# A change to a kernel

A Trainium2 kernel in raw Bass. Each change is traced through the code before it is run; then its result is given, and at the end why.

## The inputs

From the reference program:

~~~python
D_MODEL = 1024
BATCH = 1
SEQ = 256
DEPTH = 2
CHUNK = 128
A_GROUPS = 4
A_GROUP_DIM = 128
A_WIDTH = A_GROUPS * A_GROUP_DIM
B_HEADS = 4
B_HEAD_DIM = 128
B_WIDTH = B_HEADS * B_HEAD_DIM
B_ROT = B_HEAD_DIM // 4
IDX_HEADS = 4
IDX_DIM = 64
IDX_ROT = IDX_DIM // 4
TOPK_MAX = 256
Q_BLOCK = 128
C_WIDTH = 512
CONV_WIDTH = 3
N_BRANCH = 3
D_IN = 2 * A_WIDTH + 3 * B_WIDTH + IDX_HEADS * IDX_DIM + IDX_DIM + IDX_HEADS + 3 * C_WIDTH + N_BRANCH * D_MODEL
N_GROUPS = 4
EXP_PER_GROUP = 8
N_EXPERTS = N_GROUPS * EXP_PER_GROUP
TOP_K_EXP = 2
D_FF_EXPERT = 512
MOE_BLOCK = 128
ROPE_THETA = 500000.0
EPS = 1e-6
NEG = -1e30
kernel_name = "hybrid_gmlp_dsa_shortconv_hiermoe"
_drawn_inputs = setup_inputs
def setup_inputs(seed: int = 0) -> dict:
    key = jax.random.key(seed)
    ks = jax.random.split(key, 20)
    f32 = jnp.float32
    nrm = lambda k, shape, scale: jax.random.normal(k, shape, f32) * scale
    return {
        "x": nrm(ks[0], (BATCH, SEQ, D_MODEL), 1.0),
        "positions": jnp.broadcast_to(jnp.arange(SEQ, dtype=jnp.int32), (BATCH, SEQ)),
        "norm_mix_g": 1.0 + nrm(ks[1], (DEPTH, D_MODEL), 0.02),
        "norm_ffn_g": 1.0 + nrm(ks[2], (DEPTH, D_MODEL), 0.02),
        "norm_final_g": 1.0 + nrm(ks[3], (D_MODEL,), 0.02),
        "w_in": nrm(ks[4], (DEPTH, D_MODEL, D_IN), D_MODEL ** -0.5),
        "gmlp_ws": nrm(ks[5], (DEPTH, A_GROUPS, CHUNK, CHUNK), CHUNK ** -0.5),
        "gmlp_b": 1.0 + nrm(ks[6], (DEPTH, A_GROUPS, CHUNK), 0.02),
        "conv_w": nrm(ks[7], (DEPTH, CONV_WIDTH, C_WIDTH), CONV_WIDTH ** -0.5),
        "w_proj_a": nrm(ks[8], (DEPTH, A_WIDTH, D_MODEL), A_WIDTH ** -0.5),
        "w_proj_b": nrm(ks[9], (DEPTH, B_WIDTH, D_MODEL), B_WIDTH ** -0.5),
        "w_proj_c": nrm(ks[10], (DEPTH, C_WIDTH, D_MODEL), C_WIDTH ** -0.5),
        "w_out": nrm(ks[11], (DEPTH, D_MODEL, D_MODEL), D_MODEL ** -0.5),
        "router_group_w": nrm(ks[12], (DEPTH, D_MODEL, N_GROUPS), D_MODEL ** -0.5),
        "router_group_b": nrm(ks[13], (DEPTH, N_GROUPS), 0.01),
        "router_expert_w": nrm(ks[14], (DEPTH, D_MODEL, N_EXPERTS), D_MODEL ** -0.5),
        "router_expert_b": nrm(ks[15], (DEPTH, N_EXPERTS), 0.01),
        "expert_w_gate": nrm(ks[16], (DEPTH, N_EXPERTS, D_MODEL, D_FF_EXPERT), D_MODEL ** -0.5),
        "expert_w_up": nrm(ks[17], (DEPTH, N_EXPERTS, D_MODEL, D_FF_EXPERT), D_MODEL ** -0.5),
        "expert_w_down": nrm(ks[18], (DEPTH, N_EXPERTS, D_FF_EXPERT, D_MODEL), D_FF_EXPERT ** -0.5),
    }
def setup_inputs(seed=0):
    import zlib
    import numpy as np
    out = dict(_drawn_inputs(seed))
    spreads = {}
    factors = {'norm_final_g': 3.0, 'gmlp_b': 3.575, 'router_group_b': 6.879, 'router_expert_b': 5.078}
    for name, (base, spread) in spreads.items():
        noise = np.random.default_rng([zlib.crc32(name.encode()), seed]).standard_normal(out[name].shape)
        drawn = base * np.exp(spread * noise) if base else spread * noise
        out[name] = __import__('jax').numpy.asarray(drawn.astype(out[name].dtype))
    for name, factor in factors.items():
        out[name] = (out[name] * factor).astype(out[name].dtype)
    return out
~~~

## The kernel

This version passes the check below. Parts that the changes do not touch are left out, as marked.

~~~python
from contextlib import ExitStack
import numpy as np
import concourse.bass as bass
from concourse import mybir
P = 128
ALU = mybir.AluOpType
ACT = mybir.ActivationFunctionType
AX = mybir.AxisListType
F32 = mybir.dt.float32
F32R = mybir.dt.float32r
I32 = mybir.dt.int32
U32 = mybir.dt.uint32
# ... lines 13 to 21 left out
def build_trunk(nc, x_in, positions, norm_mix_g, norm_ffn_g, norm_final_g, w_in, gmlp_ws, gmlp_b, conv_w,
                w_proj_a, w_proj_b, w_proj_c, w_out, router_group_w, router_group_b,
                router_expert_w, router_expert_b, expert_w_gate, expert_w_up, expert_w_down, out):
    _, S, D = x_in.shape
    DEPTH, _, D_IN = w_in.shape
    NT = S // P
    KC = D // P
# ... lines 29 to 36 left out
    NE = router_expert_w.shape[2]
# ... lines 38 to 40 left out
    BLK = 64
    QB = P // BLK
    TURNED = P + 2 * 2 * QB
    MAIN_PAIRS = NE // QB
    OVER_BLOCKS = (2 * S) // BLK
    TAB_BLOCKS = OVER_BLOCKS + QB
    MAX_PAIRS = MAIN_PAIRS + OVER_BLOCKS // QB
    assert (S, D, NT, KC, FC) == (256, 1024, 2, 8, 4) and TOPK % 8 == 0 and TOPK <= P
# ... lines 49 to 52 left out
    C_U, C_VA = 0, WB
    C_Q, C_K, C_V = 2 * WB, 3 * WB, 4 * WB
    C_QI = 5 * WB
    N_IDX = IH * IDIM + IDIM + IH
    C_CB = C_QI + N_IDX
# ... lines 58 to 64 stand in the diff
    BRANCHES = (1, 2, 0)
    def gate_of(branch, half):
        return "gate", branch, half
    def proj_of(branch, half):
        return "proj", branch, half
# ... lines 70 to 75 left out
    RESULT = {step: n for n, step in enumerate(STEPS)}
# ... lines 77 to 84 left out
    USES += [(out_of(half), part) for part in range(2) for half in range(2)]
    USE = {use: i for i, use in enumerate(USES)}
    MIX_SLOTS = len(USES)
    HALF_USES = [i for i, (step, part) in enumerate(USES) if part == 0 and (token_major(step) or step in (out_of(0), out_of(1)))]
    PAIR_SLOTS = 6 * QB
    STAGES = 6
# ... lines 91 to 100 left out
    RAW_USES = [sum(1 for i in range(MIX_SLOTS) if raw_slot(i) == s) for s in range(SLOTS)]
    MAIN_SLOTS = MAIN_PAIRS * PAIR_SLOTS
    LOADS = [sum(1 for n in range(MAIN_SLOTS) if n % SLOTS == s) for s in range(SLOTS)]
    def pair_slot(i, p):
        return (i * PAIR_SLOTS + p) % SLOTS
    LAST = MAIN_PAIRS - 1
    OVER_SLOTS = [pair_slot(LAST, p) for p in range(PAIR_SLOTS)]
    assert len(set(OVER_SLOTS)) == PAIR_SLOTS
    def words_of(i):
        return 4 * N_IDX if USES[i][0] == G_QI else SLOT
    DVE_MIX = 121
    TRIG_READY = 11
    with ExitStack() as ctx:
        place = {}
        def sb(name, shape, dt=F32):
            place[name] = -(-nc.sbuf_base // 32) * 32, shape
            return ctx.enter_context(nc.sbuf_tensor(name, shape, dt))
        def rounded(name):
            offset, shape = place[name]
            return nc.alloc_sbuf_tensor_at(name + "_parts", shape, F32R, offset=offset)
        def psum(name):
            return ctx.enter_context(nc.psum_tensor(name, [P, 2, 512], F32))
# ... lines 123 to 136 stand in the diff
        ybT = sb("ybT", [P, HEADS, S], F32R)
        score_work = sb("score_work", [P, 2 * S])
        sel_mem = sb("sel_mem", [P, 2 * P], F32R)
        selT = sb("selT", [P, NT, P], F32R)[:, :, :]
        ident_w = sb("ident_w", [P, P + NT * 2 * QB], F32R)
        w_sum = sb("w_sum", [P, 2 * NT])
        slot_w = sb("slot_w", [P, 1])[:, :]
        gates = in_ring("gates", GATES_AT, 0, [P, 3, 4, S])
        tmp = in_ring("tmp", GATES_AT + 1, 1024, [P, 1024])
        share1 = in_ring("share1", MERGED_AT, 0, [P, 2048])
        early = [0]
        def early_tile(name, shape, dt=F32):
# ... lines 149 to 152 left out
            assert early[0] <= 3 * SLOT
            return in_ring(name, EARLY_AT, early[0] - words, shape, dt)
# ... lines 155 to 168 left out
        kT = xn[:, 1024:2048].rearrange("p (h s) -> p h s", h=HEADS)
        v_tok = gates[:, 0].rearrange("p m s -> p (m s)").rearrange("p (t n) -> p t n", t=NT)
        pT = gates[:, 1:3].rearrange("p g m s -> p (g m s)")[:, 0:3 * WB].rearrange(
            "p (k h q) -> p k h q", k=3, h=HEADS)
        ws_raw = gates[:, 2].rearrange("p m s -> p (m s)")[:, WB:2 * WB].rearrange("p (h s) -> p h s", h=HEADS)
# ... lines 174 to 180 stand in the diff
        xn_parts = rounded("xn")
        ya_high, yb_low = [xn_parts[:, i * 1024:(i + 1) * 1024].rearrange("p (c s) -> p c s", c=4) for i in range(2)]
        branch_high = (ya_high, ybT, rounded("rel"))
        branch_low = (rounded("uT"), yb_low, rounded("ycT"))
        xT = uT[:, :, :].rearrange("p h s -> p (h s)").rearrange("p (c n) -> p c n", c=KC)
        ybT_plain = nc.alloc_sbuf_tensor_at("ybT_plain", [P, 1024], F32, offset=place["ybT"][0])
# ... lines 187 to 198 stand in the diff
        before_r = sb("before_r", [P, P], F32R)
        ones_r = sb("ones_r", [P, P], F32R)
        causal = sb("causal", [P, S])
        iota = sb("iota", [P, NE])
        slots1 = sb("slots1", [P, BLK])
        thresholds = sb("thresholds", [P, S // BLK - 1])
        rows = sb("rows", [DEPTH * (KC + CONV * 4), P])
        cols = sb("cols", [P, DEPTH * (KC + CONV * 4)])
        g_mix = sb("g_mix", [P, KC])
        w_conv = sb("w_conv", [P, CONV * 4])
        g_ffn_all = sb("g_ffn_all", [P, DEPTH, KC])
        g_ffn = sb("g_ffn", [P, KC])
        rg_all = sb("rg_all", [P, DEPTH, KC, NG])
        re_all = sb("re_all", [P, DEPTH, KC, NE])
        rgb_all = sb("rgb_all", [P, DEPTH, NG])
        reb_all = sb("reb_all", [P, DEPTH, NE])
        r_w = sb("r_w", [P, KC, N_ROUTE])
# ... lines 216 to 245 left out
        NBL = NE + TAB_BLOCKS
        routing = ycT[:, :, :].rearrange("p m s -> p (m s)")
        taken = [0]
        def part(n):
            taken[0] += n
            return routing[:, taken[0] - n:taken[0]]
        elog = part(NT * NE).rearrange("p (t g e) -> p t g e", t=NT, g=NG)
        em = part(NT * NE).rearrange("p (t g e) -> p t g e", t=NT, g=NG)
        oh0 = part(NT * NE).rearrange("p (t e) -> p t e", t=NT)
# ... lines 255 to 266 stand in the diff
        spare = sb("spare", [P, 1])
        npair = sb("npair", [P, OVER_BLOCKS // QB])
        pairs_f = sb("pairs_f", [P, 1])
        pairs_i = sb("pairs_i", [P, DEPTH + 1], I32)
        over_e = sb("over_e", [P, TAB_BLOCKS])
        over_prev = sb("over_prev", [P, TAB_BLOCKS])
        over_i = sb("over_i", [P, TAB_BLOCKS], I32)
        over_r = sb("over_r", [P, TAB_BLOCKS])
        bidx = sb("bidx", [P, TAB_BLOCKS])
        landed = [sem(f"landed{s}") for s in range(SLOTS)]
# ... lines 277 to 288 left out
        pair_freed = sem("pair_freed")
# ... lines 290 to 299 left out
        ybT_ps = sem("ybT_ps")
        wsT_ps = sem("wsT_ps")
        vm_ps = sem("vm_ps")
        route_ps = sem("route_ps")
        rank_ps = sem("rank_ps")
# ... lines 305 to 311 stand in the diff
        hT_act = sem("hT_act")
        high_act = sem("high_act")
        branch_act = sem("branch_act")
        merged_act = sem("merged_act")
        merged_ps = sem("merged_ps")
# ... lines 317 to 330 left out
        y_act = sem("y_act")
# ... lines 332 to 363 left out
        y_dve = sem("y_dve")
        x_added = sem("x_added")
# ... lines 366 to 384 left out
        def sync_program(sp):
            with nc.allow_non_contiguous_dma(reason="256 positions"):
                sp.dma_start(pos_i[:, :], positions.rearrange("a (t p) -> p (a t)", p=P)).then_inc(pos_landed, 16)
            for t in range(NT):
                sp.dma_start(x[:, t, :], x_in[0, t * P:(t + 1) * P, :]).then_inc(x_landed, 16)
            sp.dma_start(rows[0:DEPTH * KC, :], norm_mix_g.rearrange("l (c p) -> (l c) p", p=P)).then_inc(rows_landed, 16)
            sp.dma_start(rows[DEPTH * KC:, :], conv_w.rearrange("l k (c p) -> (l k c) p", p=P)).then_inc(rows_landed, 16)
            for l in range(DEPTH):
                over = over_next if l else 0
                done = over + l * MAIN_PAIRS
                def load(src, s, words, done_sem):
# ... lines 396 to 398 left out
                    sp.dma_start(dst, src).then_inc(done_sem, 16)
                def load_mix(i):
                    if i >= RAWS:
                        wait_used(sp, l, i - RAWS)
                    elif l:
                        sp.wait_ge(pair_freed, ((l - 1) * MAIN_PAIRS + LAST - 1) * STAGES
# ... lines 405 to 418 left out
                def load_part(p, experts, s):
                    k, j = p // QB, p % QB
                    e = experts[j]
                    if k < 4:
                        w = (expert_w_gate, expert_w_up)[k % 2]
                        src = w.rearrange("l e (p c) n -> (l e) p (c n)", c=KC)[
                            bass.ds(e, 1), :, SLOT * (k // 2):SLOT * (k // 2 + 1)]
                    else:
                        src = expert_w_down.rearrange("l e (p c) n -> (l e) p (c n)", c=FC)[
                            bass.ds(e, 1), :, SLOT * (k - 4):SLOT * (k - 3)]
                    load(src.rearrange("e p n -> (e p) n"), s, SLOT, landed[s])
                def load_main(n):
                    i, p = n // PAIR_SLOTS, n % PAIR_SLOTS
                    load_part(p, [l * NE + i * QB + j for j in range(QB)], n % SLOTS)
                def load_ahead(s):
                    if l:
                        sp.wait_ge(pair_freed, done * STAGES)
                    load_main(s)
                for i in range(MIX_SLOTS):
                    load_mix(i)
                    if USES[i] == (G_K, 0) and l:
                        sp.wait_ge(pair_freed, done * STAGES)
                    if USES[i] == (G_CX, 0):
                        sp.dma_start(ws_raw[:, :, :], gmlp_ws.rearrange("l g t s -> l t g s")[
                            l:l + 1].rearrange("l t g s -> t (l g) s")).then_inc(ws_landed, 16)
                        sp.dma_start(bs_all[:, :], gmlp_b.rearrange("l g t -> l (g t)")[
# ... lines 445 to 447 left out
                    if USES[i][1] == 0 and USES[i][0] in [gate_of(b, 1) for b in BRANCHES]:
                        if USES[i][0][1] == BRANCHES[0]:
                            sp.wait_ge(yaT_done, l + 1)
                            sp.wait_ge(pT_ps, l * 2 + 2)
                            sp.wait_ge(dve_out, l * len(on_dve) + 1 + on_dve.index(G_CB))
                        load_ahead(EARLY_AT + BRANCHES.index(USES[i][0][1]))
                def load_raw(i):
                    wait_used(sp, l, i)
                    load_main(raw_slot(i))
                def load_high(i):
                    wait_used(sp, l, i)
                    load_main(high_slot(i))
                load_raw(MIX_SLOTS - 6)
                sp.wait_ge(merged_done, l * 2 + 2)
                load_main(GATES_AT)
                load_main(GATES_AT + 1)
                load_raw(MIX_SLOTS - 5)
                sp.wait_ge(merged_ps, l * 2 + 2)
                load_main(MERGED_AT)
# ... lines 467 to 472 stand in the diff
                        sp.wait_ge(pair_freed, (done + i) * STAGES + p // QB + 1)
                        alone(sp)
                    load_main(n)
                sp.wait_ge(pairs_known, l + 2)
                sp.wait_ge(over_known, l + 1)
                alone(sp)
                over_next = sp.value_load(pairs_i[0:1, bass.ds(l + 1, 1)], min_val=0, max_val=(l + 1) * OVER_BLOCKS // QB)
                end = over_next + (l + 1) * MAIN_PAIRS
                with sp.If(over_next > over):
                    with sp.Fori(0, nc.s_assert_within(over_next - over, 0, OVER_BLOCKS // QB)) as i:
                        experts = [sp.value_load(over_i[0:1, bass.ds(i * QB + j, 1)], min_val=0, max_val=NE - 1)
                                   for j in range(QB)]
                        for p in range(PAIR_SLOTS):
                            if p % QB == 0:
# ... lines 487 to 493 stand in the diff
                sp.dma_start(out[0, t * P:(t + 1) * P, :], xn[:, t * D:(t + 1) * D]).then_inc(out_stored, 16)
            sp.wait_ge(out_stored, 16 * NT)
        def router_loads(act):
            with nc.allow_non_contiguous_dma(reason="a few gains"):
                act.dma_start(g_ffn_all[:, :, :], norm_ffn_g.rearrange("l (p c) -> p l c", c=KC)).then_inc(router_landed, 16)
                act.dma_start(rg_all[:, :, :, :].rearrange("p l c n -> p l (c n)"),
                              router_group_w.rearrange("l (p c) n -> p l (c n)", c=KC)).then_inc(router_landed, 16)
                act.dma_start(re_all[:, :, :, :].rearrange("p l c n -> p l (c n)"),
                              router_expert_w.rearrange("l (p c) n -> p l (c n)", c=KC)).then_inc(router_landed, 16)
                act.dma_start(rgb_all[:, :, :].rearrange("p l n -> p (l n)"),
                              router_group_b.rearrange("(a l) n -> a (l n)", a=1).to_broadcast([P, DEPTH * NG])).then_inc(router_landed, 16)
                act.dma_start(reb_all[:, :, :].rearrange("p l n -> p (l n)"),
                              router_expert_b.rearrange("(a l) n -> a (l n)", a=1).to_broadcast([P, DEPTH * NE])).then_inc(router_landed, 16)
        def pool_program(pool):
# ... lines 508 to 517 left out
            gp.iota(slots1[:, :], pattern=[[1, BLK]], base=1, channel_multiplier=0, allow_small_or_imprecise_dtypes=True)
            gp.iota(iota[:, :], pattern=[[1, NE]], base=0, channel_multiplier=0, allow_small_or_imprecise_dtypes=True)
            gp.iota(bidx[:, :], pattern=[[1, TAB_BLOCKS]], base=0, channel_multiplier=0, allow_small_or_imprecise_dtypes=True)
            gp.iota(thresholds[:, :], pattern=[[BLK, S // BLK - 1]], base=BLK, channel_multiplier=0, allow_small_or_imprecise_dtypes=True)
# ... lines 522 to 528 left out
            for l in range(DEPTH):
# ... lines 530 to 533 left out
        def scalar_program(act):
# ... lines 535 to 541 left out
            for l in range(DEPTH):
                over = over_next if l else 0
                start = over + l * MAIN_PAIRS
                def even_bank(ps, b, dst, gain):
# ... lines 546 to 549 left out
                def mixing_norm():
                    sqrt_table()
                    act.wait_ge(x_landed, 16 * NT)
                    act.wait_ge(x_added, start * 2 + 1)
                    sc.activation(xn[:, 0:D], x[:, 0, :], ACT.Square, accum_out=ss[:, 0:1]).then_inc(ss_act, 1)
# ... lines 555 to 557 left out
                    sc.activation(xn[:, 0:D], x[:, 0, :], ACT.Copy, scale=rstd[:, 0:1]).then_inc(xn_act, 1)
# ... lines 559 to 563 left out
                def router_norm():
                    sqrt_table()
                    act.wait_ge(dve_out, (l + 1) * len(on_dve))
                    sc.activation(xn[:, 0:D], x[:, 0, :], ACT.Square, accum_out=ss[:, 0:1]).then_inc(ss_act, 1)
# ... lines 568 to 578 left out
                def high(*uses):
                    for i in uses:
# ... lines 581 to 583 left out
                        sc.activation(high_and_low(i)[0], mix_slot(i), ACT.Copy).then_inc(high_act, 1)
# ... lines 585 to 587 left out
                def merged_part(half):
                    act.wait_ge(merged_ps, l * 2 + half + 1)
                    sc.activation(merged_high[:, 4 * half:4 * half + 4, :].rearrange("p (b c) s -> p b (c s)", b=2),
                                  (psC, psD)[half][:, :, :], ACT.Copy).then_inc(merged_act, 1)
# ... lines 592 to 596 left out
                ps = result(G_QI)
                sc.activation(idx[:, :, 0:320], ps[:, :, 0:320], ACT.Copy)
                sc.activation(idx[:, :, 384:388], ps[:, :, 320:324], ACT.Copy).then_inc(act_out, 1)
                high(*unit_slots(2))
                sc.activation(q_tok, result(G_Q)[:, :, :], ACT.Copy).then_inc(act_out, 1)
                act.wait_ge(idxT_ps, l + 1)
                sc.activation(qiT[:, :, :], psC[:, 0, :].rearrange("p (a s) -> p a s", a=2), ACT.Copy)
                sc.activation(kiT[:, :], psC[:, 1, 0:S], ACT.Copy).then_inc(idxT_act, 1)
                high(*unit_slots(3))
                sc.activation(k_tok, result(G_K)[:, :, :], ACT.Copy).then_inc(act_out, 1)
# ... lines 607 to 612 left out
                for r in range(2):
                    ins = sc.activation(rel[:, r::2, :], psC[:, r, :].rearrange("p (a s) -> p a s", a=2), ACT.Relu, scale=IDX_SCALE)
                ins.then_inc(rel_act, 1)
                high(unit_slots(4)[1])
                sc.activation(v_tok, result(G_V)[:, :, :], ACT.Copy).then_inc(act_out, 1)
                high(*unit_slots(5))
                act.wait_ge(qT_ps, l + 1)
                sc.activation(qT.rearrange("p (b h) s -> p b (h s)", b=2), psD[:, :, :], ACT.Copy).then_inc(qT_act, 1)
# ... lines 621 to 623 left out
                sc.activation(kT.rearrange("p (b h) s -> p b (h s)", b=2), psC[:, :, :], ACT.Copy).then_inc(kT_act, 1)
# ... lines 625 to 627 left out
                for b, pr, nk in ((0, p0, P), (1, rel, S)):
# ... lines 629 to 637 left out
                sc.activation(pT[:, 0, :, :].rearrange("p h q -> p (h q)"), psD[:, 1, :], ACT.Copy)
                sc.activation(pT[:, 1:3, :, :].rearrange("p k h q -> p k (h q)"), psC[:, :, :], ACT.Copy).then_inc(pT_act, 1)
                high(*unit_slots(10))
                act.wait_ge(ybT_ps, l + 1)
                sc.activation(ybT[:, :, :].rearrange("p (b h) s -> p b (h s)", b=2), psD[:, :, :], ACT.Copy).then_inc(ybT_act, 1)
                act.wait_ge(wsT_ps, l + 1)
                sc.activation(wsT[:, :, :].rearrange("p h s -> p (h s)"), psC[:, 0, :], ACT.Copy).then_inc(wsT_act, 1)
                act.wait_ge(dve_out, l * len(on_dve) + 1 + on_dve.index(G_CB))
                sc.activation(branch_high[2][:, :, :], ycT[:, :, :], ACT.Copy).then_inc(branch_act, 1)
# ... lines 647 to 656 left out
                sc.activation(ya_high, uT[:, :, :], ACT.Copy).then_inc(branch_act, 1)
# ... lines 658 to 661 left out
                    gate(branch, 1)
                    high(*unit_slots(16 + i))
                merged_part(0)
                high(*unit_slots(19))
                merged_part(1)
# ... lines 667 to 673 stand in the diff
                        own = psD[o, 1, P + j:P + j + NT * (TURNED + 2 * QB)].rearrange("p (t n) -> p t n", t=NT)[:, :, 0:2 * QB:QB]
                        sc.activation(w_sum[o, :].rearrange("p (t h) -> p t h", t=NT), own, ACT.Copy, accum_out=slot_w[o, :])
                    sc.activation(selT, psD[:, 1, 0:NT * TURNED].rearrange("p (t n) -> p t n", t=NT)[:, :, 0:P],
                                  ACT.Copy).then_inc(selT_act, 1)
                    act.wait_ge(pair_freed, g * STAGES + 3)
                    sc.activation(silu, psB[:, 0, :], ACT.Silu).then_inc(silu_act, 1)
# ... lines 680 to 697 stand in the diff
        def vector_program(dve):
            v = nc.vector
            count = [0]
            def setup(ins):
# ... lines 702 to 706 left out
            v.memset(total[:, :], 0.0).then_inc(x_added, 1)
# ... lines 708 to 713 left out
            setup(v.tensor_scalar(ang[:, 1], ang[:, 2], 1.0 / TWO_PI, ROUND_MAGIC, ALU.mult, ALU.add))
            setup(v.tensor_scalar(ang[:, 1], ang[:, 1], ROUND_MAGIC, None, ALU.subtract))
            setup(v.scalar_tensor_tensor(ang[:, 2], ang[:, 1], -TWO_PI_HI, ang[:, 2], ALU.mult, ALU.add))
            setup(v.scalar_tensor_tensor(ang[:, 2], ang[:, 1], -TWO_PI_MID, ang[:, 2], ALU.mult, ALU.add))
            setup(v.scalar_tensor_tensor(ang[:, 2], ang[:, 1], -TWO_PI_LO, ang[:, 2], ALU.mult, ALU.add))
# ... lines 719 to 721 left out
            setup(v.tensor_scalar(ang[:, 1], ang[:, 1], -1.0, float(np.pi / 2), ALU.mult, ALU.add))
            assert count[0] == TRIG_READY
# ... lines 724 to 729 left out
            def variance(src, scale, step):
                step(v.tensor_scalar(var[:, :], src, scale, EPS, ALU.mult, ALU.add))
                v.reciprocal(inv[:, :], var[:, :]).then_inc(inv_dve, 1)
            def newton_step(n, step):
# ... lines 734 to 736 left out
                step(v.tensor_scalar(newton[:, :], newton[:, :], -0.5, 1.5, ALU.mult, ALU.add))
                return v.tensor_tensor(rstd[:, :], rstd[:, :], newton[:, :], ALU.mult)
            for l in range(DEPTH):
# ... lines 740 to 746 left out
                def low(*uses):
                    for i in uses:
                        dve.wait_ge(high_act, l * MIX_SLOTS + i + 1)
                        high_part, low_part = high_and_low(i)
                        v.tensor_tensor(low_part, mix_slot(i), high_part, ALU.subtract).then_inc(low_dve, 1)
                def parameters():
                    v.tensor_copy(g_mix[:, :], cols[:, bass.ds(l * KC, KC)]).then_inc(layer_cols, 1)
# ... lines 754 to 764 left out
                def mixing_norm():
# ... lines 766 to 768 left out
                    v.tensor_scalar(xn[:, D:2 * D], x[:, 1, :], rstd[:, 1:2], None, ALU.mult).then_inc(xn_dve, 1)
# ... lines 770 to 871 left out
                ps = result(G_CC)
                v.tensor_tensor(zz, ps[:, :, :].rearrange("p b (m s) -> p b m s", m=2), zz, ALU.mult).then_inc(dve_out, 1)
# ... lines 874 to 884 left out
                ps = result(G_CB)
# ... lines 886 to 889 left out
                v.tensor_tensor(yb_low.rearrange("p (b h) s -> p b (h s)", b=2), psD[:, :, :],
                                ybT[:, :, :].rearrange("p (b h) s -> p b (h s)", b=2), ALU.subtract).then_inc(branch_low_dve, 1)
                dve.wait_ge(branch_act, l * 2 + 1)
                v.tensor_tensor(branch_low[2][:, :, :], ycT[:, :, :], branch_high[2][:, :, :], ALU.subtract).then_inc(branch_low_dve, 1)
# ... lines 894 to 910 left out
                v.tensor_tensor(branch_low[0][:, :, :], uT[:, :, :], ya_high, ALU.subtract).then_inc(branch_low_dve, 1)
                low(*unit_slots(13))
                def merged_part(half):
                    dve.wait_ge(merged_act, l * 2 + half + 1)
                    v.tensor_tensor(merged_low[half].rearrange("p (b c) s -> p b (c s)", b=2), (psC, psD)[half][:, :, :],
                                    merged_high[:, 4 * half:4 * half + 4, :].rearrange("p (b c) s -> p b (c s)", b=2),
                                    ALU.subtract).then_inc(merged_low_dve, 1)
# ... lines 918 to 942 left out
                for half in range(2):
                    n = RESULT[out_of(half)]
                    dst = x[:, :, 512 * half:512 * half + 512]
                    v.tensor_tensor(dst, dst, result(n)[:, :, :], ALU.add).then_inc(dve_out, 1)
                dve.wait_ge(dve_out, (l + 1) * len(on_dve))
                router_norm()
                dve.wait_ge(route_ps, l + 1)
# ... lines 950 to 962 left out
                v.tensor_tensor(ex[:, :, 0:NG], glog[:, :, 0:NG], gtop[:, :, 0:1].to_broadcast([P, NT, NG]), ALU.subtract)
# ... lines 964 to 967 left out
                link(v.tensor_tensor(em[:, :, :, :].rearrange("p t g e -> p (t g) e"), elog[:, :, :, :].rearrange("p t g e -> p (t g) e"),
                                     gpen[:, :, :].rearrange("p t g -> p (t g)").unsqueeze(2).to_broadcast([P, NT * NG, EPG]),
                                     ALU.add), True)
# ... lines 971 to 976 left out
                v.tensor_tensor(ex[:, :, NG:NG + 1], etop[:, :, 1:2], etop[:, :, 0:1], ALU.subtract).then_inc(route_args, 1)
# ... lines 978 to 982 left out
                v.tensor_tensor(member[:, :, :], oh0[:, :, :], oh1[:, :, :], ALU.add).then_inc(members, 1)
                dve.wait_ge(route_exp, l + 1)
                link(v.tensor_reduce(gsum[:, :], ex[:, :, 0:NG], AX.X, ALU.add))
                link(v.scalar_tensor_tensor(tw[:, :, 1:2], ex[:, :, NG:NG + 1], 1.0, gsum[:, :].unsqueeze(2), ALU.add, ALU.mult))
# ... lines 987 to 990 left out
                v.tensor_tensor(wt_tab[:, :, 0:NE], oh0[:, :, :], oh1[:, :, :], ALU.add)
                def choose(i, g):
                    blk = i * QB
                    iota_b = slots1[:, :].unsqueeze(1).unsqueeze(1).to_broadcast([P, NT, QB, BLK])
                    v.tensor_tensor(sel, pos_tab[:, :, bass.ds(blk, QB)].unsqueeze(3).to_broadcast([P, NT, QB, BLK]),
# ... lines 996 to 1000 left out
                def weight_parts(cols):
                    link(v.tensor_copy(wt_parts[:, :, 0, cols], wt_tab[:, :, cols]))
                    link(v.tensor_tensor(wt_parts[:, :, 1, cols], wt_tab[:, :, cols], wt_parts[:, :, 0, cols], ALU.subtract))
                dve.wait_ge(rank_ps, l + 1)
                rk = psD[:, 0, 0:2 * NE].rearrange("p (t e) -> p t e", t=NT)
                link(v.scalar_tensor_tensor(pos_tab[:, :, 0:NE], rk, 1.0, member[:, :, :], ALU.add, ALU.mult))
                choose(0, start)
                weight_parts(slice(0, NE))
                choose_weights(0)
                def gathered(g):
                    for b in range(2):
# ... lines 1012 to 1022 stand in the diff
                    choose_weights(i + 1)
                def pair_rest(g, gather_next, beside_down=None):
                    dve.wait_ge(pair_freed, g * STAGES + 4)
                    dve.wait_ge(silu_act, g + 1)
                    v.scalar_tensor_tensor(hid, silu, slot_w, psB[:, 1, :], ALU.mult, ALU.mult).then_inc(hid_done, 1)
                    if gather_next:
# ... lines 1029 to 1037 stand in the diff
                                         thresholds[:, :].unsqueeze(1).to_broadcast([P, NE, nb]), ALU.is_gt))
                    link(v.tensor_reduce(cumA[:, 16:], beyond[:, :, :], AX.X, ALU.add))
                    link(v.tensor_reduce(total[:, :], cumA[:, 16:], AX.X, ALU.add))
                    link(v.tensor_scalar(npair[:, :], bidx[:, 0:OVER_BLOCKS:QB], total[:, 0:1], None, ALU.is_lt))
                    link(v.tensor_reduce(total[:, :], npair[:, :], AX.X, ALU.add))
                    link(v.scalar_tensor_tensor(pairs_f[:, :], total[:, :], 0.0, pairs_f[:, :], ALU.add, ALU.add))
                    v.tensor_copy(pairs_i[:, bass.ds(l + 1, 1)], pairs_f[:, :]).then_inc(pairs_known, 1)
                def overflow_experts():
                    src, dst = cumA, cumB
                    for s in (1, 2, 4, 8, 16):
                        link(v.tensor_tensor(dst[:, 16:], src[:, 16:], src[:, 16 - s:16 + NE - s], ALU.add))
                        src, dst = dst, src
                    cum = src[:, 16:].unsqueeze(1).to_broadcast([P, TAB_BLOCKS, NE])
                    link(v.tensor_tensor(over1, cum, bidx[:, :].unsqueeze(2).to_broadcast([P, TAB_BLOCKS, NE]), ALU.is_le))
                    v.tensor_reduce(over_e[:, :], over1, AX.X, ALU.add)
                    link(v.tensor_tensor(over2, over1, cum, ALU.mult))
                    link(v.tensor_reduce(over_prev[:, :], over2, AX.X, ALU.max))
                    link(v.tensor_tensor(over_prev[:, :], bidx[:, :], over_prev[:, :], ALU.subtract))
                    v.tensor_scalar(over_prev[:, :], over_prev[:, :], 1.0, float(BLK), ALU.add, ALU.mult)
                    v.tensor_scalar(over_i[:, :], over_e[:, :], float(NE - 1), None, ALU.min).then_inc(over_known, 1)
                def overflow_tables():
                    link(v.tensor_tensor(over1, iota[:, :].unsqueeze(1).to_broadcast([P, TAB_BLOCKS, NE]),
                                         over_e[:, :].unsqueeze(2).to_broadcast([P, TAB_BLOCKS, NE]), ALU.is_equal))
                    for t in range(NT):
                        link(v.tensor_tensor(over2, over1, pos_tab[:, t:t + 1, 0:NE].to_broadcast([P, TAB_BLOCKS, NE]), ALU.mult))
                        link(v.tensor_reduce(over_r[:, :], over2, AX.X, ALU.add))
                        v.tensor_tensor(pos_tab[:, t, NE:], over_r[:, :], over_prev[:, :], ALU.subtract)
                        link(v.tensor_tensor(over2, over1, wt_tab[:, t:t + 1, 0:NE].to_broadcast([P, TAB_BLOCKS, NE]), ALU.mult))
                        link(v.tensor_reduce(wt_tab[:, t, NE:], over2, AX.X, ALU.add))
# ... lines 1067 to 1079 left out
                end = over_next + (l + 1) * MAIN_PAIRS
# ... lines 1081 to 1085 left out
                add_rows(end - 1, last=True)
                dve.wait_ge(x_added, end * 2 + 1)
                assert linked[0] == DVE_MIX, f"DVE_MIX = {linked[0]}"
            link_n = [0]
            def last(ins):
# ... lines 1091 to 1094 left out
            dve.wait_ge(ss_act, 2 * DEPTH + 1)
# ... lines 1096 to 1101 left out
        def tensor_program(pe):
            te = nc.tensor
# ... lines 1104 to 1106 left out
            te.transpose(psD[:, 1, 0:n_rows], rows[:, :], ident[0:n_rows, 0:n_rows]).then_inc(cols_ps, 1)
            pe.wait_ge(setup_done, 1)
            for l in range(DEPTH):
# ... lines 1110 to 1115 left out
                def product(o, xs, ws, weights_stationary, start, stop):
                    for i, (a, b) in enumerate(TERMS):
                        first, second = (ws[b], xs[a]) if weights_stationary else (xs[a], ws[b])
# ... lines 1119 to 1130 left out
                def norm_transposes(which):
# ... lines 1132 to 1136 left out
                    for b in range(4):
                        ps = (psA, psB)[b // 2]
# ... lines 1139 to 1144 left out
                def group(step):
                    n = N_IDX if step == G_QI else WB
                    ps = (psA, psB)[RESULT[step] % 2]
# ... lines 1148 to 1182 left out
                def head_transposes(src, ps, ready, freed, done_sem):
# ... lines 1184 to 1240 left out
                head_transposes(k_tok, psC, k_roped, lambda: pe.wait_ge(rel_act, l * 2 + 2), kT_ps)
# ... lines 1242 to 1280 left out
                for part in range(2):
                    for half in range(2):
# ... lines 1283 to 1286 left out
                        if half == 0:
                            pe.wait_ge(merged_low_dve, l * 2 + part + 1)
                        for t in range(NT):
                            for c in range(4):
                                m = 4 * part + c
                                o = slice(t * P, (t + 1) * P)
                                ins = product((psA, psB)[n % 2][:, t, :], [merged_high[:, m, o], merged_low[part][:, c, o]],
                                              [wp[:, c, :] for wp in w], False, m == 0, m == KC - 1)
                        if part == 0:
                            ins.then_inc(half_used, 1)
                        if part == 0 and half == 0:
                            merged_transposes(1)
                        if part == 1:
                            ins.then_inc(mixed, 1)
                norm_transposes(1)
                for c in range(KC):
# ... lines 1303 to 1306 left out
                    for t in range(NT):
                        ins = te.matmul(psC[:, t, 0:N_ROUTE], hT[:, c, t * P:(t + 1) * P], r_w[:, c, :],
                                        start=c == 0, stop=c == KC - 1)
                ins.then_inc(route_ps, 1)
                spin(14)
                pe.wait_ge(members, l + 1)
                for o, w, t, start, stop in ((0, before_r, 0, True, True), (1, ones_r, 0, True, False), (1, before_r, 1, False, True),
                                             (2, ones_r, 0, True, False), (2, ones_r, 1, False, True)):
                    ins = te.matmul(psD[:, 0, o * NE:(o + 1) * NE], w[:, :], member[:, t, :], start=start, stop=stop)
                ins.then_inc(rank_ps, 1)
                def expert_arrived(i, p, tail):
                    s = OVER_SLOTS[p] if tail else pair_slot(i, p)
                    count = l * LOADS[s] + (LOADS[s] + i if tail else (i * PAIR_SLOTS + p) // SLOTS + 1)
# ... lines 1320 to 1323 left out
                def gather(b):
                    for c in range(4 * b, 4 * b + 4):
                        for t in range(NT):
                            o = t * D + c * P
                            ins = te.matmul(psA[:, b, (c % 4) * P:(c % 4 + 1) * P], xn[:, o:o + P],
                                            sel_plain[:, t, :], start=t == 0, stop=t == NT - 1)
                    ins.then_inc(gather_ps, 1)
                def gate_up(i, k, tail):
                    half, o = k // 2, k % 2
                    at = [expert_arrived(i, k * QB + j, tail) for j in range(QB)]
                    for c in range(4):
                        for j in range(QB):
                            w = slot(at[j], SLOT).rearrange("p (c n) -> p c n", c=4)
                            ins = te.matmul(psB[j * BLK:(j + 1) * BLK, o, :], xT[:, 4 * half + c, j * BLK:(j + 1) * BLK], w[:, c, :],
                                            start=half == 0 and c == 0, stop=half == 1 and c == 3)
                    ins.then_inc(pair_freed, 1)
                def down(i, k, tail):
                    at = [expert_arrived(i, (4 + k) * QB + j, tail) for j in range(QB)]
                    for c in range(2):
                        for n in range(2):
                            for j in range(QB):
                                w = slot(at[j], SLOT).rearrange("p (c n) -> p c n", c=2)
# ... lines 1346 to 1362 stand in the diff
                    pe.wait_ge(xT_done, g * 2 + 2)
                    if not first:
                        scatter(g - 1, 0)
                    gate_up(i, 1, tail)
                    if not first:
                        scatter(g - 1, 1)
                    pe.wait_ge(pair_w_ready, g + l + 1)
                    for t in range(NT):
                        ins = te.matmul(psD[:, 1, t * TURNED:(t + 1) * TURNED], sel[:, t].rearrange("p j n -> p (j n)"), ident_w[:, :],
                                        start=True, stop=True)
                    ins.then_inc(selT_ps, 1)
                    gate_up(i, 2, tail)
                    gate_up(i, 3, tail)
                    if gather_next:
                        pe.wait_ge(sel_ready, g + l + 2)
                        pe.wait_ge(x_added, g * 2 + 1)
                        gather(0)
                    pe.wait_ge(hid_done, g + 1)
                    for c in range(FC):
                        ins = te.transpose(psD[:, 0, c * P:(c + 1) * P], hid[:, c::FC], ident[:, :])
                    ins.then_inc(hidT_ps, 1)
                    if gather_next:
                        gather(1)
                    pe.wait_ge(hidT_act, g + 1)
                    for k in range(2):
                        down(i, k, tail)
# ... lines 1389 to 1392 left out
                for i in range(MAIN_PAIRS - 1):
                    pair(done + i, i, i == 0, i < LAST - 1)
# ... lines 1395 to 1397 left out
                end = over_next + (l + 1) * MAIN_PAIRS
                with pe.Fori(0, nc.s_assert_within(over_next - over + 1, 1, MAX_PAIRS - LAST)) as i:
                    g = done + LAST + i
                    pe.wait_ge(sel_ready, g + l + 1)
                    pe.wait_ge(x_added, g * 2 - 1)
# ... lines 1403 to 1410 stand in the diff
        @block.gpsimd
        def _(pool):
            pool_program(pool)
        @block.scalar
# ... lines 1415 to 1439 left out
~~~

## The check

Each version is built for the chip and then run in the instruction-level simulator with its race detector on. The run must end, and the outputs must be finite and agree with the reference within bounds. A version can fail by a data race, a semaphore race, a deadlock, NaN or inf, wrong values, a read of memory that it has not written, or a refusal by the build. The simulator fills memory that was never written with NaN and refuses most reads of bytes that still belong to an earlier tile.

## Change 1, to the kernel above

~~~diff
--- before.py
+++ after.py
@@ -58,7 +58,10 @@
     C_CC, C_CX = C_CB + WB, C_CB + 2 * WB
     C_GATE = C_CB + 3 * WB
     assert C_GATE + 3 * D == D_IN
-    SLOTS = 18
+    SLOTS = 20
+    RING_SLOTS = 18
+    HT_SLOT, LOW_SLOT = 18, 19
+    FINAL_AT = 12
     SLOT = 2048
     GROUPS = [C_QI, C_Q, C_K, C_V, C_VA, C_U, C_CX, C_CC, C_CB]
     G_QI, G_Q, G_K, G_V, G_VA, G_U, G_CX, G_CC, G_CB = range(9)
@@ -123,14 +126,15 @@
         def sem(name):
             return ctx.enter_context(nc.semaphore(name))
         psA, psB, psC, psD = psum("psA"), psum("psB"), psum("psC"), psum("psD")
-        ring = sb("ring", [P, SLOTS, SLOT])
+        ring = sb("ring", [P, RING_SLOTS, SLOT])
         ring_at = place["ring"][0]
         def in_ring(name, slot, words, shape, dt=F32):
             return nc.alloc_sbuf_tensor_at(name, shape, dt, offset=ring_at + 4 * (slot * SLOT + words))
+        hT = sb("hT", [P, KC, S])
+        low_mem = sb("low_mem", [P, 2048])
+        assert [place[name][0] for name in ("hT", "low_mem")] == [ring_at + 4 * SLOT * s for s in (HT_SLOT, LOW_SLOT)]
         x = sb("x", [P, NT, D])
         xn = sb("xn", [P, NT * D])
-        hT = sb("hT", [P, KC, S])
-        low_y = sb("low_y", [P, 2048])
         rel = sb("rel", [P, HEADS, S])
         uT = sb("uT", [P, HEADS, S])
         ycT = sb("ycT", [P, 4, S])
@@ -174,7 +178,7 @@
         ring_slots = [in_ring(f"slot{s}", s, 0, [P, SLOT]) for s in range(SLOTS)]
         slot_parts = {s: in_ring(f"parts{s}", s, 0, [P, SLOT], F32R)
                       for s in list(HIGH_AT) + list(range(RAW0, RAW0 + RAWS))}
-        low_parts = rounded("low_y")
+        low_parts = rounded("low_mem")
         hT_low = low_parts[:, :].rearrange("p (c s) -> p c s", c=KC)
         hT_high = rounded("hT")
         merged_high, merged_low = hT_high, (hT_low[:, 0:4, :], hT_low[:, 4:8, :])
@@ -187,12 +191,10 @@
         hidT = ybT_plain[:, 0:512].rearrange("p (c n) -> p c n", c=FC)
         hid = ybT_plain[:, 512:1024]
         silu = score_work[:, :]
-        y_high, y_low = [low_parts[:, i * 1024:(i + 1) * 1024].rearrange("p (n w) -> p n w", n=2) for i in range(2)]
+        y_main, y_final = [part[:, :, :].rearrange("p (a h) s -> p a (h s)", a=2) for part in (branch_high[2], branch_low[0])]
         sel = sel_mem[:, :].rearrange("p (t j n) -> p t j n", t=NT, j=QB)
         sel_plain = sel_mem[:, :].bitcast(F32).rearrange("p (t n) -> p t n", t=NT)
-        over1 = rel[:, 0:2].rearrange("p h s -> p (h s)")[:, 0:TAB_BLOCKS * NE].rearrange("p (b e) -> p b e", e=NE)
-        over2 = rel[:, 2:4].rearrange("p h s -> p (h s)")[:, 0:TAB_BLOCKS * NE].rearrange("p (b e) -> p b e", e=NE)
-        gfin = hT[:, :, :].rearrange("p c s -> p (c s)")[:, 0:D]
+        gfin = in_ring("gfin", FINAL_AT, 0, [P, D])[:, :]
         ident = sb("ident", [P, P])
         before = sb("before", [P, P])
         ones = sb("ones", [P, P])
@@ -255,12 +257,16 @@
         oh1 = part(NT * NE).rearrange("p (t e) -> p t e", t=NT)
         part(NT * NE)
         member = branch_low[2][:, :, :].rearrange("p m s -> p (m s)")[:, taken[0] - NT * NE:taken[0]].rearrange("p (t e) -> p t e", t=NT)
-        beyond = part(NE * (S // BLK - 1)).rearrange("p (e k) -> p e k", e=NE)
+        assert TAB_BLOCKS * NE <= taken[0]
+        over1 = routing[:, 0:TAB_BLOCKS * NE].rearrange("p (b e) -> p b e", e=NE)
         pos_tab = part(NT * NBL).rearrange("p (t b) -> p t b", t=NT)
         wt_tab = part(NT * NBL).rearrange("p (t b) -> p t b", t=NT)
         part(2 * NT * NBL)
         wt_parts = branch_low[2][:, :, :].rearrange("p m s -> p (m s)")[:, taken[0] - 2 * NT * NBL:taken[0]].rearrange(
             "p (t h b) -> p t h b", t=NT, h=2)
+        shared = part(max(NE * (S // BLK - 1), TAB_BLOCKS * NE))
+        beyond = shared[:, 0:NE * (S // BLK - 1)].rearrange("p (e k) -> p e k", e=NE)
+        over2 = shared[:, 0:TAB_BLOCKS * NE].rearrange("p (b e) -> p b e", e=NE)
         cumA = sb("cumA", [P, 16 + NE])
         cumB = sb("cumB", [P, 16 + NE])
         total = sb("total", [P, 1])
@@ -305,7 +311,7 @@
         gather_ps = sem("gather_ps")
         selT_ps = sem("selT_ps")
         hidT_ps = sem("hidT_ps")
-        scatter_ps = [sem(f"scatter_ps{t}") for t in range(NT)]
+        scatter_ps = [sem(f"scatter_ps{n}") for n in range(2)]
         ss_act = sem("ss_act")
         root = sem("root")
         xn_act = sem("xn_act")
@@ -467,6 +473,9 @@
                 for i in range(MIX_SLOTS - 4, MIX_SLOTS):
                     load_high(i)
                     load_raw(i)
+                load_main(LOW_SLOT)
+                sp.wait_ge(route_ps, l + 1)
+                load_main(HT_SLOT)
                 for n in range(SLOTS, MAIN_SLOTS):
                     i, p = (n - SLOTS) // PAIR_SLOTS, (n - SLOTS) % PAIR_SLOTS
                     if p % QB == 0:
@@ -487,7 +496,7 @@
                                 sp.wait_ge(pair_freed, (done + LAST + i) * STAGES + p // QB + 1)
                                 alone(sp)
                             load_part(p, [l * NE + e for e in experts], OVER_SLOTS[p])
-            sp.wait_ge(route_ps, DEPTH)
+            sp.wait_ge(pair_freed, (end - 1) * STAGES + 1)
             sp.dma_start(gfin, norm_final_g.rearrange("(a d) -> a d", a=1).to_broadcast([P, D])).then_inc(gfin_landed, 16)
             for t in range(NT):
                 sp.wait_ge(final_done, t + 1)
@@ -667,7 +676,12 @@
                 router_norm()
                 act.wait_ge(route_args, l + 1)
                 sc.activation(ex[:, :, :], ex[:, :, :], ACT.Exp).then_inc(route_exp, 1)
-                def pair(g):
+                def y_rounded(g, n, to):
+                    sc.activation(to[:, 0, :], psC[:, n, :], ACT.Copy).then_inc(y_act, 1)
+                def pair(g, first=False):
+                    if not first:
+                        act.wait_ge(scatter_ps[0], g)
+                        y_rounded(g - 1, 1, y_main)
                     act.wait_ge(selT_ps, g + 1)
                     for j in range(QB):
                         o = slice(j * BLK, (j + 1) * BLK)
@@ -680,18 +694,20 @@
                     act.wait_ge(hidT_ps, g + 1)
                     sc.activation(hidT.rearrange("p c n -> p (c n)"), psD[:, 0, :], ACT.Copy).then_inc(hidT_act, 1)
                     act.wait_ge(pair_freed, g * STAGES + STAGES)
-                    for n in range(2):
-                        sc.activation(y_high[:, n, :], psC[:, n, :], ACT.Copy).then_inc(y_act, 1)
+                    if not first:
+                        act.wait_ge(scatter_ps[1], g)
+                    y_rounded(g, 0, y_main)
                 for i in range(MAIN_PAIRS - 1):
-                    pair(start + i)
+                    pair(start + i, i == 0)
                 act.wait_ge(pairs_known, l + 2)
                 alone(act)
                 over_next = act.value_load(pairs_i[0:1, bass.ds(l + 1, 1)], min_val=0, max_val=(l + 1) * OVER_BLOCKS // QB)
                 end = over_next + (l + 1) * MAIN_PAIRS
                 with act.Fori(0, nc.s_assert_within(over_next - over + 1, 1, MAX_PAIRS - LAST)) as i:
                     pair(start + LAST + i)
+                y_rounded(end - 1, 1, y_final)
             sqrt_table()
-            act.wait_ge(x_added, end * 2)
+            act.wait_ge(x_added, end * 2 + 1)
             sc.activation(xn[:, 0:D], x[:, 0, :], ACT.Square, accum_out=ss[:, 0:1]).then_inc(ss_act, 1)
             act.wait_ge(inv_dve, 3 * DEPTH + 1)
             sc.activation(rstd[:, :], inv[:, :], ACT.Sqrt).then_inc(root, 1)
@@ -1012,11 +1028,18 @@
                         dve.wait_ge(gather_ps, g * 2 + b + 1)
                         v.tensor_tensor(xT[:, 4 * b:4 * b + 4, :], psA[:, b, :].rearrange("p (c n) -> p c n", c=4),
                                               g_ffn[:, 4 * b:4 * b + 4].unsqueeze(2).to_broadcast([P, 4, P]), ALU.mult).then_inc(xT_done, 1)
+                def y_rest(g, n, to):
+                    dve.wait_ge(y_act, g * 2 + n + 1)
+                    v.tensor_tensor(to[:, 1, :], psC[:, n, :], to[:, 0, :], ALU.subtract).then_inc(y_dve, 1)
                 def add_rows(g, last=False):
-                    for t in range(NT):
-                        dve.wait_ge(scatter_ps[t], g + 1)
-                        v.tensor_tensor(x[:, t, :].rearrange("p (b n) -> p b n", b=2), x[:, t, :].rearrange("p (b n) -> p b n", b=2),
-                                        (psB if last and t else psA)[:, :, :], ALU.add).then_inc(x_added, 1)
+                    if last:
+                        y_rest(g, 1, y_final)
+                    for n in range(2):
+                        dve.wait_ge(scatter_ps[n], g + 1)
+                        to = x[:, :, n * 512:(n + 1) * 512]
+                        v.tensor_tensor(to, to, (psB if last and n else psA)[:, :, :], ALU.add).then_inc(x_added, 1)
+                        if n == 0 and not last:
+                            y_rest(g, 1, y_main)
                 def choose_next(i, g):
                     dve.wait_ge(selT_ps, g + 1)
                     choose(i + 1, g + 1)
@@ -1029,9 +1052,7 @@
                         gathered(g + 1)
                     if beside_down:
                         beside_down()
-                    for n in range(2):
-                        dve.wait_ge(y_act, g * 2 + n + 1)
-                        v.tensor_tensor(y_low[:, n, :], psC[:, n, :], y_high[:, n, :], ALU.subtract).then_inc(y_dve, 1)
+                    y_rest(g, 0, y_main)
                 def pair_count():
                     nb = S // BLK - 1
                     link(v.tensor_tensor(beyond[:, :, :], psD[:, 0, 2 * NE:3 * NE].unsqueeze(2).to_broadcast([P, NE, nb]),
@@ -1346,17 +1367,18 @@
                                 ins = te.matmul(psC[j * BLK:(j + 1) * BLK, n, :], hidT[:, 2 * k + c, j * BLK:(j + 1) * BLK],
                                                 w[:, c, n * 512:(n + 1) * 512], start=k == 0 and c == 0, stop=k == 1 and c == 1)
                     ins.then_inc(pair_freed, 1)
-                def scatter(g, t, last=False):
-                    ps = psB if last and t else psA
-                    if t == 0:
+                def scatter(g, n, last=False):
+                    ps = psB if last and n else psA
+                    y = y_final if last and n else y_main
+                    if n == 0:
                         pe.wait_ge(selT_act, g + 1)
-                        pe.wait_ge(y_dve, g * 2 + 2)
                     elif not last:
                         pe.wait_ge(x_added, g * 2 + 2)
-                    for n in range(2):
-                        te.matmul(ps[:, n, :], selT[:, t, :], y_high[:, n, :], start=True, stop=False)
-                        ins = te.matmul(ps[:, n, :], selT[:, t, :], y_low[:, n, :], start=False, stop=True)
-                    ins.then_inc(scatter_ps[t], 1)
+                    pe.wait_ge(y_dve, g * 2 + n + 1)
+                    for t in range(NT):
+                        te.matmul(ps[:, t, :], selT[:, t, :], y[:, 0, :], start=True, stop=False)
+                        ins = te.matmul(ps[:, t, :], selT[:, t, :], y[:, 1, :], start=False, stop=True)
+                    ins.then_inc(scatter_ps[n], 1)
                 def pair(g, i, first, gather_next, tail=False):
                     pe.wait_ge(xT_done, g * 2 + 1)
                     gate_up(i, 0, tail)
@@ -1403,8 +1425,8 @@
                     gather(0)
                     gather(1)
                     pair(g, i, False, False, tail=True)
-                for t in range(NT):
-                    scatter(end - 1, t, last=True)
+                for n in range(2):
+                    scatter(end - 1, n, last=True)
         @block.sync
         def _(sp):
             sync_program(sp)
~~~

### Trace

1. The hunks in order.
 - SLOTS goes 18 to 20; RING_SLOTS=18, HT_SLOT=18, LOW_SLOT=19, FINAL_AT=12.
 - The ring has 18 slots; hT and low_mem are placed right behind it, and an assert pins their addresses. low_y goes.
 - low_parts is rounded from low_mem.
 - y_high/y_low become y_main (rel, uT) and y_final, built from branch_high[2] and branch_low[0]. over1/over2 leave rel; gfin moves to ring slot 12.
 - over1 now covers routing[0:TAB_BLOCKS*NE]; beyond and over2 share a new part.
 - scatter_ps is indexed by column half n.
 - sync: loads of slots 19 and 18 after the mix; the gfin wait changes.
 - scalar: y_rounded; half 1 of pair g-1 is rounded in pair g; the final wait is end*2+1.
 - vector: y_rest, add_rows by column half.
 - tensor: scatter by half n, one y half for both token tiles.

2. Addresses. A slot is 2048 words, 8192 bytes; hT is 8*256=2048 words, low_mem 2048. The ring ends at ring_at+18*8192, and a 32-aligned start makes hT exactly slot 18 and low_mem slot 19. The assert holds. Total SBUF is unchanged except for the routing parts, which live inside ycT. ring_slots for s=18,19 address hT and low_mem through in_ring, allocated at an offset. No space growth.

3. Routing size. ycT holds 4*256=1024 words. NE=32, QB=2, OVER_BLOCKS=512/64=8, TAB_BLOCKS=10, NBL=42. Parts: elog 64, em 64, oh0 64, (lines between the hunks: oh1 64, one unnamed 64), giving 320 unless the left-out lines before the hunk add more; the hunk header starts at oh1 right after oh0, so 320. Assert 320<=320 holds. pos_tab 84, wt_tab 84, 168: total 656. shared is max(32*3=96, 320)=320: 976<=1024. This fits.

4. Does over1 overwrite something live? It covers elog, em, oh0, oh1 and the member range. member itself is branch_low[2], which is rounded("ycT"), the same bytes 256..320. over1 is written in overflow_experts, after pair_count. member is read by rank matmuls (rank_ps waited by the vector engine before pos_tab) and by the pos_tab operation. oh0/oh1 feed wt_tab before choose(0). So every reader precedes on the vector queue, with `link` waits between it and over1's write, or under rank_ps. Closed.

5. y_main bytes. branch_high[2] is rounded("rel"), [P,4,256], and branch_low[0] is rounded("uT"). y_main is one view per element of the tuple: the comprehension gives y_main=rel, y_final=uT, each [P,2,512], with a=0 the high part and a=1 the low part. Both are F32R, as the matmul with selT needs. xT is uT viewed as [P,8,128], so y_final overwrites xT. y_final is written after the loop, for pair end-1: y_rounded waits psC; the last xT reads are gate_up(…,3), and the scalar engine has waited pair_freed g*6+6 in pair g. Closed. Does the next layer's uT meet scatter(end-1,1)? The vector engine's x_added wait (end*2+1) precedes its next layer; scatter 1 has signalled before that. Closed for the vector engine. rel: over1/over2 no longer use it.

6. First pair of a layer, i=0: not first is skipped, so y_rounded(g,0) writes rel without a scatter wait. rel's prior readers are branch products, finished before the mixed result. Closed by dve_out in router_norm.

7. y_act order. For g: half 0 is the (2g+1)th increment, half 1 in pair g+1 the (2g+2)th. Per-layer: after the Fori, y_rounded(end-1,1,y_final) completes 2*end. y_rest(g,n) waits g*2+n+1. Counts match. Vector: y_dve half 0 at 2g+1 in pair_rest(g), half 1 at 2g+2 in add_rows(g). PE waits g*2+n+1. Match.

8. psC between pairs. down(g) fills psC[:,0] and [:,1]; half 1 is read by the scalar engine after scatter_ps[0] for g and by the vector engine in add_rows(g). down(g+1) begins with start=True on psC bank 1. Does the PE wait for those reads? In pair g+1 the PE does scatter(g,0), gate_up 1, scatter(g,1), which waits y_dve g*2+2, so both reads end before down(g+1). Bank 0: y_dve 2g+1 waited in scatter(g,0). At the last pair, psC goes to the next layer under x_added. Closed.

9. y_main reuse. y_rounded(g,1,y_main) waits scatter_ps[0]>=g+1 (called in pair g+1 with argument g+1): scatter(g,0) done reading. The vector engine's write of to[:,1] waits y_act 2g+2, after scatter 0. y_rounded(g+1,0) waits scatter_ps[1]>=g+1. The low write y_rest(g+1,0) follows y_act. Last: scatter(end-1,0) reads rel while y_final is filled in uT. Is psA free? scatter(g,0) writes psA banks 0,1 after xT_done g*2+4, as before; scatter(g,1) waits x_added g*2+2.

10. x_added count. memset gives 1; add_rows(g) adds 2. After half 0 of g the count is 2g+2, after half 1 2g+3. scatter(g,1) waits 2g+2: half 0 added. gather for g+2 in pair g+1 waits (g+1)*2+1=2g+3. Match. Final scalar: previously end*2, which sufficed when row tile 0 alone was finished; now half columns force end*2+1. Done. Does mixing_norm wait start*2+1? Yes.

11. Deadlock question. Scalar pair(g+1) begins with scatter_ps[0]; the PE reaches scatter(g,0) after gate_up 0 and xT_done g+1. Vector must issue y_rest(g,0) before anything that waits on later scalar work; pair_rest(g) ends with it. add_rows(g) then waits scatter_ps[0], y_act 2g+2 and scatter_ps[1]: scalar half 1 needs only scatter_ps[0]. choose_next(g+1) waits selT_ps(g+2), issued by the PE after scatter(g,1). If choose_next preceded add_rows on the vector queue, the PE would hang; old scatter(g,1) already needed x_added 2g+2, so the order is the same. For the tail scalar rounding after Fori: y_final needs no scatter, vector waits it first. The PE's scatter(end-1,0) waits y_dve 2*end-1, fine.

12. hT and low_mem loads. load_main(LOW_SLOT) follows load_high/load_raw waits through MIX_SLOTS-1; the low half of merged is read by out products, the last of which also use the last slot. wait_used for i=MIX_SLOTS-1 (part 1, half 1) implies all out products done. But does norm_transposes(1) write hT_low? For which=1 the router matmul uses plain hT, F32; printed text shows only hT read. hT: route_ps waited. In layer 1, the mix norm writes hT and hT_low while slots 18,19 must be finished with main pairs.

13. Slots 18,19 at the tail. MAIN_PAIRS=16, PAIR_SLOTS=12, MAIN_SLOTS=192. LAST=15: OVER_SLOTS are (180+p)%20: 0..11. The last loads of 18,19 are n=178,179, in pair 14. With 18 slots, 180%18=0, so OVER_SLOTS was 0..11 too. In layer 1 hT is written after x_added start*2+1, all pairs finished. Loads for the next-layer mix wait pair_freed of LAST-1 for slots 12..17, and low loads again after mix. FINAL_AT=12: slot 12 last holds n=172, pair 14; gfin waits pair_freed (end-1)*6+1, so pair 14 is finished on the in-order PE. Closed.

14. Prefetch refills: n from 20, i=(n-20)//12, waits pair_freed (done+i)*6+p//2+1: slot n%20 held load n-20, pair i, part p. Correct. But the initial 0..19 must all be loaded before: 12 raws/highs, gates, merged, early three, plus 18,19. HIGH_AT and such are hard positions within left-out lines; raw_slot compares s over range(SLOTS), giving 0 for 18,19. LOADS for 18,19 are 9 each, for 0..11 ten. expert_arrived uses l*LOADS+(n//20)+1. The MIX landing counts are in left-out lines. The landed sems rise from 18 to 20 while the total of semaphores stays within the 256 on the core, of which some are reserved, as far as visible.

15. DVE_MIX counts link calls; y_rest adds none, nor were old ones linked. The add over x[:,:,half] against psA[P,2,512] has [P,2,512] on both. psD/psB last: scatter(end-1,1) into psB, whose silu readers finished by hid_done. final wait chain holds. LOW_SLOT load order: sync loads 19 before HT waits route_ps, and route_ps does not depend on later sync loads.

16. Forecast: the riskiest new access is y_rounded(g,1,y_main) overwriting rel, closed by `act.wait_ge(scatter_ps[0], g)`. Next is the load into hT, closed by `sp.wait_ge(route_ps, l + 1)`. No fault is met in the printed lines; what stays open is the left-out use of wait_used and slot bookkeeping.

Verdict before the run: it passes the check (chance of passing: 77 in 100).

### Result

The version passed the check. It also gave the right result on a Trainium2 chip.

## Why change 1 passed

A near version failed with a data race:

~~~text
RaceCondition: Single-core race (core 0)
READ(x) without proper synchronization with prior op WRITE(x) which is DVE instruction #832, but this READ is only synchronized with DVE instructions through #831.
Prior Instruction I-4604 : DVE TensorTensor wait:S[scatter_ps1]>=R[DVE_tmp_4599] out=[dt.float32@x_set+512:[[2048, 128], [1024, 2], [1, 512]]] in=[dt.float32@x_set+512:[[2048, 128], [1024, 2], [1, 512]], dt.float32@psB_set:[[1024, 128], [1, 1024]]] op=AluOpType.add  update:S[x_added]++1
[cut]
~~~

From that version to this one:

~~~diff
--- before.py
+++ after.py
@@ -708,5 +708,5 @@
                 y_rounded(end - 1, 1, y_final)
             sqrt_table()
-            act.wait_ge(x_added, end * 2)
+            act.wait_ge(x_added, end * 2 + 1)
             sc.activation(xn[:, 0:D], x[:, 0, :], ACT.Square, accum_out=ss[:, 0:1]).then_inc(ss_act, 1)
             act.wait_ge(inv_dve, 3 * DEPTH + 1)
~~~

The easiest place to break is the final norm's first read of `x`. `x_added` is 1 after `v.memset(total[:, :], 0.0).then_inc(x_added, 1)` and gains two per `add_rows`. For the last pair g = end-1 it is therefore 2*end after n = 0 and 2*end+1 after n = 1.

Before the change each increment finished one row tile, so `end * 2` meant that `x[:, 0, :]` was whole. Now `to = x[:, :, n * 512:(n + 1) * 512]` covers both row tiles but half the columns. `sc.activation(xn[:, 0:D], x[:, 0, :], ACT.Square, ...)` reads all 1024 columns, so it needs both increments, and `act.wait_ge(x_added, end * 2 + 1)` asks for them.

The near version differs only in that wait. Its message names a Vector add that waits on `scatter_ps1`, takes `psB_set` and writes `x_set+512`: the last n = 1 add, DVE #832. The read is synchronized only through #831, likely the n = 0 add, which stands just before it in `add_rows`. The message's shown part does not name the reader; it is likely that Square.

The counts come from the code. That the engines need a semaphore to be ordered is in the Trainium skill's architecture page. The near version on a chip: not run.

The trace in hindsight. Step 10 decided it: it recounted 2g+2 and 2g+3 and saw that column halves force `end*2+1`. Step 16 gave the top risk to `rel` instead.

Step 14's "12 raws/highs" is not borne out by the printed lines: the printed calls are six `load_raw` (1+1+4) and four `load_high`, ten in all. With gates 2, merged 1, early 3 and slots 18 and 19 that is 18; the other two of 20 would have to stand in left-out lines.

Step 1 is loose in "y_main (rel, uT)": as step 5 says, `y_main` is `rel` and `y_final` is `uT`. Step 4 is wrong in its unit: "256..320" counts 4-byte words, not bytes.

Steps 4 and 11 rest on left-out call order, step 12 on the left-out `wait_used`, step 13 for slots 12..17 and step 14 for raw and high slots on left-out lines. The pass settles those doubts for the inputs run.

To carry over. When a change splits a producer's work along another axis, recheck each wait on its semaphore: the old count may now cover only part of what the reader takes.
